# A change to a kernel

A Trainium2 kernel in raw Bass. Each change is traced through the code before it is run; then its result is given, and at the end why.

## The inputs

From the reference program:

~~~python
D_MODEL = 2048
BATCH = 1
SEQ = 512
DEPTH = 1
CHUNK = 64
HEAD_DIM = 128
SWA_Q_HEADS = 8
SWA_KV_HEADS = 2
SWA_GROUP = SWA_Q_HEADS // SWA_KV_HEADS
WINDOW = 128
WINDOW_CHUNKS = WINDOW // CHUNK
FOX_HEADS = 8
Q_BLOCK = 128
ROPE_THETA = 10000.0
D_FF = ((8 * D_MODEL // 3 + 255) // 256) * 256
EPS = 1e-6
NEG_INF = -1e30
SWA_Q_W = SWA_Q_HEADS * HEAD_DIM
SWA_KV_W = SWA_KV_HEADS * HEAD_DIM
FOX_W = FOX_HEADS * HEAD_DIM
IN_WIDTHS = (SWA_Q_W, SWA_KV_W, SWA_KV_W, FOX_W, FOX_W, FOX_W, FOX_HEADS, D_MODEL, D_MODEL)
IN_TOTAL = sum(IN_WIDTHS)
kernel_name = 'hybrid_swa_sink_fox_swiglu_adaln_block'
_drawn_inputs = setup_inputs
def setup_inputs(seed: int = 0) -> dict:
    key = jax.random.key(seed)
    ks = jax.random.split(key, 20)
    L, D = DEPTH, D_MODEL
    def nrm(k, shape, scale):
        return jax.random.normal(k, shape, jnp.float32) * scale
    return {
        'x': nrm(ks[0], (BATCH, SEQ, D), 1.0),
        'c': nrm(ks[1], (BATCH, D), 1.0),
        'w_ada': nrm(ks[2], (L, D, 6 * D), 0.5 * D ** -0.5),
        'b_ada': nrm(ks[3], (L, 6 * D), 0.01),
        'norm1_w': 1.0 + nrm(ks[4], (L, D), 0.02),
        'w_in': nrm(ks[5], (L, D, IN_TOTAL), D ** -0.5),
        'b_forget': 1.0 + nrm(ks[6], (L, FOX_HEADS), 0.5),
        'swa_q_norm_w': 1.0 + nrm(ks[7], (L, HEAD_DIM), 0.02),
        'swa_k_norm_w': 1.0 + nrm(ks[8], (L, HEAD_DIM), 0.02),
        'swa_sinks': nrm(ks[9], (L, SWA_Q_HEADS), 0.5),
        'fox_q_norm_w': 1.0 + nrm(ks[10], (L, HEAD_DIM), 0.02),
        'fox_k_norm_w': 1.0 + nrm(ks[11], (L, HEAD_DIM), 0.02),
        'w_o_swa': nrm(ks[12], (L, SWA_Q_W, D), SWA_Q_W ** -0.5),
        'w_o_fox': nrm(ks[13], (L, FOX_W, D), FOX_W ** -0.5),
        'w_out': nrm(ks[14], (L, D, D), D ** -0.5),
        'norm2_w': 1.0 + nrm(ks[15], (L, D), 0.02),
        'w_ffn_in': nrm(ks[16], (L, D, 2 * D_FF), D ** -0.5),
        'w_ffn_out': nrm(ks[17], (L, D_FF, D), D_FF ** -0.5),
    }
def setup_inputs(seed=0):
    import zlib
    import numpy as np
    out = dict(_drawn_inputs(seed))
    spreads = {}
    factors = {'b_ada': 5.848,
     'norm1_w': 8.0,
     'swa_q_norm_w': 8.0,
     'swa_k_norm_w': 8.0,
     'swa_sinks': 8.0,
     'fox_q_norm_w': 8.0,
     'fox_k_norm_w': 8.0,
     'norm2_w': 8.0}
    for name, (base, spread) in spreads.items():
        noise = np.random.default_rng([zlib.crc32(name.encode()), seed]).standard_normal(out[name].shape)
        drawn = base * np.exp(spread * noise) if base else spread * noise
        out[name] = __import__('jax').numpy.asarray(drawn.astype(out[name].dtype))
    for name, factor in factors.items():
        out[name] = (out[name] * factor).astype(out[name].dtype)
    return out
~~~

## The kernel

This version passes the check below. Parts that the changes do not touch are left out, as marked.

~~~python
from contextlib import ExitStack
import numpy as np
import concourse.bass as bass
from concourse import mybir
P = 128
ALU = mybir.AluOpType
ACT = mybir.ActivationFunctionType
F32 = mybir.dt.float32
F32R = mybir.dt.float32r
D = 2048
S = 512
TB = S // P
KD = D // P
DH = 128
# ... lines 15 to 31 left out
UK = 4
UN = 2 * P
RING = 4
LEAD = 3
GK = 2
G_N = KD // GK
RG = (4, 4, 4, 2, 2)
RG0 = (0, 4, 8, 12, 14)
R_SLOTS = 3
# ... lines 41 to 45 left out
C_R, C_N, C_I = B_R + B_N * (B_I - 1) + B_LAST, 4, D // UN
D_R, D_N, D_I = C_R + C_N * C_I, 8, D // UN // 2
E_R = D_R + D_N * D_I
STEP = KD // UK
# ... lines 50 to 54 left out
C_U = B_U + B_N * (B_I - 1) + B_LAST
D_U = C_U + 2 * C_N * C_I
HB = 2 * P
BLOCKS = 7
# ... lines 59 to 65 stand in the diff
    table = []
    for s in range(PAIRS):
        for g in range(PG):
            table.append((0, g, s, PAIRS))
    for g in range(PG, FG):
        for s in range(PAIRS):
            table.append((1, g, s, PAIRS))
# ... lines 73 to 80 stand in the diff
LAST_C = len(CHUNKS) - 1
Q_BASE = [sum(7 * g[3] for g in GROUPS[:i]) for i in range(NG)]
S_BASE = [sum(g[3] for g in GROUPS[:i]) for i in range(NG)]
STEPS = [(i, idx, d) for i in range(NG) for idx in range(7) for d in range(GROUPS[i][3])]
RING2 = 3
def step_no(i, idx, d):
    return Q_BASE[i] + idx * GROUPS[i][3] + d
def done_no(i, idx):
    return step_no(i, idx, GROUPS[i][3] - 1) + 1
ROWS0 = P + 3 * S + 2 * P
CONST_W = ROWS0 + 2 * S + HQ
def shape_constants():
    half = DH // 2
# ... lines 94 to 108 left out
def build_block(nc, x, c, w_ada, b_ada, norm1_w, w_in, b_forget, swa_q_norm_w, swa_k_norm_w,
                swa_sinks, fox_q_norm_w, fox_k_norm_w, w_o_swa, w_o_fox, w_out, norm2_w,
                w_ffn_in, w_ffn_out, consts, out):
    with ExitStack() as ctx:
        def sem(name):
            return ctx.enter_context(nc.semaphore(name))
        T = 4 * S
        arena_base = (nc.sbuf_base + 31) // 32 * 32
        arena_bytes = nc.sbuf_usable_end - arena_base
        def at(name, offset, cols, dt=F32):
            assert offset + 4 * cols <= arena_bytes, (name, offset, cols)
            return nc.alloc_sbuf_tensor_at(name, [P, cols], dt, offset=arena_base + offset)
        H = 0
        STORE = H + 2 * KD * T
        RAW = STORE + 36 * T
        WHI = RAW + RING * 4 * UK * UN
        WLO = WHI + RING * 4 * UK * UN
        SMALL = WLO + RING * 4 * UK * UN
        ONES = SMALL + 2400
        FORGET = ONES + 4 * P
# ... lines 129 to 157 left out
        mov = at("mov", H, PAIRS * 2 * CW, F32R)
        blocks_of = [at("blocks0", STORE + 24 * T, 8 * HB), at("blocks1", STORE + 28 * T, 8 * HB)]
        ht = at("ht", STORE + 32 * T, 2 * S)
        q12 = [at("q12_0", STORE + 34 * T, 2 * HB, F32R), at("q12_1", FORGET + 9 * T, 2 * HB, F32R)]
        u_stage = at("u_stage", STORE + 28 * T, 2 * CW, F32R)
        w_sum = [at("w_sum0", WHI + 14 * T, 4 * HB), at("w_sum1", FORGET + 7 * T, 4 * HB)]
# ... lines 164 to 179 stand in the diff
        small_all = at("small_all", SMALL, (ONES - SMALL) // 4)
        small, o = {}, 0
        for name, cols in (("ident", P), ("ones", P), ("mod", 6 * KD), ("bada", 6 * KD), ("vec", 52),
# ... lines 183 to 189 left out
        ident, ones, mod, bada, vec = (small[n] for n in ("ident", "ones", "mod", "bada", "vec"))
# ... lines 191 to 230 left out
        bank = [ctx.enter_context(nc.psum_tensor(f"bank{b}", [P, S], F32)) for b in range(8)]
        x_fm = nc.dram_tensor("x_fm", [KD, P, S], F32).ap()
        gate_fm = nc.dram_tensor("gate_fm", [2 * KD, P, S], F32).ap()
        y_fm = nc.dram_tensor("y_fm", [KD, P, S], F32).ap()
        u_fm = nc.dram_tensor("u_fm", [FG, BLOCKS, P, S], F32).ap()
        y_tm = nc.dram_tensor("y_tm", [TB, P, D], F32).ap()
        g2_row = nc.dram_tensor("g2_row", [1, D], F32).ap()
        raw_landed = [sem(f"raw_landed{s}") for s in range(RING)]
# ... lines 239 to 242 left out
        x_landed = [sem(f"x_landed{t}") for t in range(TB)]
        ones_set, vecs_turned, vecs_copied, cact_done = (
            sem("ones_set"), sem("vecs_turned"), sem("vecs_copied"), sem("cact_done"))
        chunk_landed = [sem(f"chunk_landed{j}") for j in range(R_SLOTS)]
        weights_ready = sem("weights_ready")
        g_landed = [sem("g_landed0"), sem("g_landed1")]
        x_squared, r_root, r_ready, diag_ready = (
            sem("x_squared"), sem("r_root"), sem("r_ready"), sem("diag_ready"))
        x_turned, xt_copied, xt_dve, x_spilled, xn_ready, xn_copied = (
            sem("x_turned"), sem("xt_copied"), sem("xt_dve"), sem("x_spilled"), sem("xn_ready"), sem("xn_copied"))
# ... lines 253 to 273 left out
        xr_landed = [sem("xr_landed0"), sem("xr_landed1")]
# ... lines 275 to 277 left out
        e_raw = [sem(f"e_raw{n}") for n in range(RING)]
        sums_done, hi_p, hi_s, lo_p, lo_s = sem("sums_done"), sem("hi_p"), sem("hi_s"), sem("lo_p"), sem("lo_s")
        e_unit, prod_done = sem("e_unit"), sem("prod_done")
        h2_blocks, h2_comb, h2_hi, q_ready = sem("h2_blocks"), sem("h2_comb"), sem("h2_hi"), sem("q_ready")
        ev_act, ev_dve = sem("ev_act"), sem("ev_dve")
        t_ready, h2_hi_t = sem("t_ready"), sem("h2_hi_t")
        sg_done, u_mul, u_comb, u_hi_done, u_ready, u_stored = (
# ... lines 285 to 291 stand in the diff
        w_oa_k = w_o_swa[0].rearrange("(t p) n -> p t n", p=P)
        w_of_k = w_o_fox[0].rearrange("(t p) n -> p t n", p=P)
# ... lines 294 to 297 left out
        out_tb = out[0].rearrange("(t p) n -> t p n", p=P)
        def tile(t, n, width=S):
            if isinstance(n, int):
                return t[:, n * width:(n + 1) * width]
            return t[:, bass.ds(n * width, width)]
# ... lines 303 to 310 left out
        after = {id(a): b for a, b in zip((ph_a, ph_b, ph_c), (ph_b, ph_c, ph_d))}
# ... lines 312 to 351 left out
        def chunk(c):
            w = RG[c // STEP] * P
            slot = c % R_SLOTS * RING * UK * UN
# ... lines 355 to 381 left out
        FIRST_SLOT = {1: 0, 2: 1, 4: 0, 5: 1, 6: 0, 7: 1}
        FIRST_AFTER = {3: 0, 4: 1, 5: 2, 6: 4, 7: 5}
# ... lines 384 to 405 stand in the diff
            if what == "t":
                return sums_done, n + d + 1
            if what == "r":
                return sums_done, n + steps + (d + 1 if d < steps - 1 else steps)
            if what == "q":
                return sums_done, n + 2 * steps + d + 1
            return sums_done, n + 3 * steps + d + 1
        def evicted(i, idx):
            first = sum(1 for g in GROUPS if g[0] == 0)
            if i < first and idx < 3:
                return ev_act, 2 * (FG - PG) + 2 * (3 * i + idx + 1)
# ... lines 417 to 431 stand in the diff
        swa_blocks = [list(range(max(qb - 1, 0), qb + 1)) for qb in range(TB)]
        def starts(blocks):
# ... lines 434 to 444 left out
        def _(sp):
            sp.dma_start(ident[:], consts[:, 0:P]).then_inc(const_landed, 16)
# ... lines 447 to 462 left out
            def load_first(p):
                k0 = p * GK
# ... lines 465 to 504 left out
            def load_gates(i, n):
                for j in range(n):
                    split(B_R + B_N * i + j - RING)
                    c0 = G0 + (j // 4) * D + i * UN
# ... lines 509 to 530 left out
            for v, (part, g, s, steps) in enumerate(UNITS):
                if v >= RING:
                    sp.wait_ge(lo_p, v - RING + 1)
                    if v - RING >= V0:
                        sp.wait_ge(sums_done, 3 * (v - RING - V0 + 1))
                dst = e_raw_slot(v).rearrange("p (k n) -> p k n", k=2)
                for half, c0 in enumerate((DFF + g * HB, g * HB)):
                    sp.dma_start(dst[:, :, half * HB:(half + 1) * HB],
                                 w_fi_k[:, 2 * s:2 * s + 2, c0:c0 + HB]).then_inc(e_raw[v % RING], 16)
            def load_w(i, d, k, n, dst, got):
# ... lines 541 to 591 stand in the diff
                if ks[0] == 0:
                    pe.wait_ge(lo_done, r + 1)
                whi, wlo = unit(w_hi, slot), unit(w_lo, slot)
                for k in ks:
                    if ready is not None:
                        pe.wait_ge(ready, reads(k0 + k))
                    for t, b in enumerate(banks):
# ... lines 599 to 603 left out
                        mm = nc.tensor.matmul(bank[b][:], lhsT=wlo[:, cols], rhs=xh, start=False, stop=last_k)
                if ks[-1] == UK - 1:
                    mm.then_inc(unit_done, 1)
            def cols_of_step(s):
                pe.wait_ge(ada_summed, s + 3)
                pe.wait_ge(col_copied, s + 1)
                for t in range(2):
                    mm = nc.tensor.matmul(bank[4][:, t:t + 1], lhsT=ada_sum[:, t * P:(t + 1) * P],
# ... lines 612 to 839 left out
            def plain_unit(v, g, s):
# ... lines 841 to 843 left out
                for k in range(2):
                    for part in range(2):
                        for t in range(2):
# ... lines 847 to 858 left out
                            else:
# ... lines 860 to 864 left out
                                mm = nc.tensor.matmul(b[:], lhsT=wl, rhs=later[0], start=False, stop=last,
# ... lines 866 to 869 left out
            for v, (part, g, s, steps) in enumerate(UNITS):
# ... lines 871 to 879 left out
                pe.wait_ge(lo_s, v - V0 + 1)
                for idx, (bk, wb, qb) in enumerate(products):
# ... lines 882 to 884 left out
                    for t in range(2):
# ... lines 886 to 892 left out
                        mm = nc.tensor.matmul(dst, lhsT=wl, rhs=xh, start=False, stop=last, skip_group_check=True)
                    if last and idx < BLOCKS - 1:
# ... lines 895 to 902 stand in the diff
                        pe.wait_ge(ev_act, 2 * e + 1 + idx)
# ... lines 904 to 943 stand in the diff
                    x = piece(2 * d + s, u_piece)
# ... lines 945 to 951 stand in the diff
                        mm = nc.tensor.matmul(dst, lhsT=xl, rhs=tile(wh, s), start=False, stop=last, skip_group_check=True)
                mm.then_inc(e_unit, 1)
        @block.scalar
        def _(act):
            def split(ph, i, j, last):
                at_ = ahead(ph, i, j, last)
                if at_ is None:
                    return
                r, slot, use = numbers(*at_)
                act.wait_ge(raw_landed[slot], use * 32 + 32)
                act.wait_ge(unit_done, r - RING + 1)
                ws = numbers(at_[0], 0, at_[2])[0] % RING
                view = [unit(t, s) for t, s in ((w_raw, slot), (w_hi, ws))]
                nc.scalar.activation(view[1], view[0], ACT.Copy).then_inc(hi_done, 1)
# ... lines 966 to 1260 left out
            def evict(g):
# ... lines 1262 to 1265 left out
                nc.scalar.activation(blk(b0, 0, 2), bank[4][:], ACT.Copy).then_inc(ev_act, 1)
# ... lines 1267 to 1270 left out
            def u_high(g):
                act.wait_ge(u_comb, 3 * g + 3)
                if g == 0:
                    act.wait_ge(t_ready, PAIRS)
                else:
                    act.wait_ge(u_stored, 16 * g)
                nc.scalar.activation(u_stage[:].rearrange("p (b h n) -> p b h n", b=BLOCKS, h=2)[:, :, 0, :],
                                     blk(b0, 1, 7).rearrange("p (b n) -> p b n", b=BLOCKS), ACT.Copy).then_inc(u_hi_done, 1)
            def high_2(q):
# ... lines 1280 to 1287 stand in the diff
                    act.wait_ge(e_unit, NV + q - RING2 + 1)
                elif q == 1:
                    act.wait_ge(lo_s, NV - V0)
                else:
                    act.wait_ge(e_unit, NV - 2 if q == 0 else NV - 1)
                nc.scalar.activation(hi_ring[q % RING2][:], source[:], ACT.Copy).then_inc(hi_p, 1)
# ... lines 1294 to 1316 stand in the diff
            for s in range(PAIRS):
                high_p(2 * s + 2)
                if s + 1 < PAIRS:
# ... lines 1320 to 1348 left out
            for q, (i, idx, d) in enumerate(STEPS):
                if q >= RING2:
                    high_2(q)
                if q == RING2:
                    silu(FG - 1)
                if q == RING2 + 3:
# ... lines 1355 to 1362 stand in the diff
            def split(ph, i, j, last):
                at_ = ahead(ph, i, j, last)
                if at_ is None:
                    return
                r, slot, use = numbers(*at_)
# ... lines 1368 to 1370 left out
                v.tensor_tensor(lo, raw, hi.bitcast(F32), ALU.subtract).then_inc(lo_done, 1)
# ... lines 1372 to 1716 left out
            def evict(g, w):
# ... lines 1718 to 1731 left out
                v.tensor_tensor(c21, bank[3][:], c21, ALU.add).then_inc(ev_dve, 1)
                dve.wait_ge(e_unit, w + 1)
                dve.wait_ge(ev_dve, 7 * (g - PG) + 4)
                v.tensor_tensor(c12, bank[2][:], c12, ALU.subtract).then_inc(ev_dve, 1)
            def u_product(g):
                dve.wait_ge(ev_dve, 7 * (g - PG) + 6)
                for t in range(2):
                    dve.wait_ge(sg_done, 2 * g + t + 1)
                    dst = blk(b0, 2 - 2 * t, 2)
                    v.tensor_tensor(dst, blk(b0, 4 + 2 * t, 2), dst, ALU.mult).then_inc(u_mul, 1)
            def u_low(g):
                dve.wait_ge(u_hi_done, g + 1)
                stage = u_stage[:].rearrange("p (b h n) -> p b h n", b=BLOCKS, h=2)
                v.tensor_tensor(stage[:, :, 1, :], blk(b0, 1, 7).rearrange("p (b n) -> p b n", b=BLOCKS),
# ... lines 1746 to 1752 stand in the diff
            def form_t(i, d):
                dve.wait_ge(lo_p, NV + step_no(i, 0, d) + 1)
                dve.wait_ge(*y_landed_2(i, d))
# ... lines 1756 to 1801 stand in the diff
            low_p(1)
            h2_low(0)
            for s in range(PAIRS - 1):
# ... lines 1805 to 1831 left out
            for w in range(V0, NV):
# ... lines 1833 to 1860 left out
                g = ends(w - 4)
                if g is not None and 0 < g < FG:
# ... lines 1863 to 1874 stand in the diff
                if idx == 0 and d and q >= RING2:
                    form_t(i, d - 1)
# ... lines 1877 to 1885 left out
                if q == RING2 + 3:
                    u_low(FG - 1)
                if idx == 2:
# ... lines 1889 to 1900 stand in the diff
            g = nc.gpsimd
            pool.sem_inc(ada_summed, 2 + ADA0_STEPS)
# ... lines 1903 to 1912 left out
            def add_halves(s, accs, s_set):
                pool.wait_ge(ada_mac, s * (STEP * UK) + STEP * UK)
# ... lines 1915 to 1931 left out
            c0 = P + 2 * S
# ... lines 1933 to 1971 left out
            def residuals(i, last):
                for q in range(2):
                    pool.wait_ge(x2_done, 4 * i + 2 * q + 2)
                    pool.dma_start(xr[:, 2 * q * S:(2 * q + 2) * S].rearrange("p (k s) -> p k s", k=2),
                                   x_fm[bass.ds(4 * i + 2 * q, 2)].rearrange("k p s -> p k s")
                                   ).then_inc(xr_landed[q], 16)
                for q in range(2):
# ... lines 1979 to 1983 left out
                    pool.dma_start(y_fm[bass.ds(2 * d, 2)].rearrange("k p s -> p k s"),
                                   x2[:, bass.ds(2 * d * S, 2 * S)].rearrange("p (k s) -> p k s", k=2)
                                   ).then_inc(y_spilled, 16)
# ... lines 1987 to 2005 stand in the diff
                               u_stage[:].bitcast(F32).rearrange("p (b n) -> p b n", b=BLOCKS)).then_inc(u_stored, 16)
# ... lines 2007 to 2079 stand in the diff
def kernel(**inputs):
    import concourse.bacc as bacc
# ... lines 2082 to 2095 left out
~~~

## The check

Each version is built for the chip and then run in the instruction-level simulator with its race detector on. The run must end, and the outputs must be finite and agree with the reference within bounds. A version can fail by a data race, a semaphore race, a deadlock, NaN or inf, wrong values, a read of memory that it has not written, or a refusal by the build. The simulator fills memory that was never written with NaN and refuses most reads of bytes that still belong to an earlier tile.

## Change 1, to the kernel above

~~~diff
--- before.py
+++ after.py
@@ -59,7 +59,7 @@
 CW = BLOCKS * HB
 PAIRS = KD // 2
 FG = DFF // HB
-CHUNKS = (8, 8, 6)
+CHUNKS = (6, 8, 8)
 PG = 2
 V0 = PG * PAIRS
 def ffn_units():
@@ -73,8 +73,11 @@
     return table
 UNITS = ffn_units()
 NV = len(UNITS)
-assert sum(CHUNKS) == FG and CHUNKS[0] == PAIRS and all(n % 2 == 0 for n in CHUNKS)
-PRODUCTS = ((1, "b11", "a"), (3, "t", "c"), (5, "r", "a"), (2, "b21", "b"), (4, "q", "a"), (6, "b22", "c"), (0, "n", "a"))
+assert sum(CHUNKS) == FG and max(CHUNKS) == PAIRS and all(n % 2 == 0 for n in CHUNKS)
+PRODUCTS = ((1, "b11", "a"), (3, "t", "c"), (5, "r", "a"), (6, "b22", "c"), (4, "q", "a"), (2, "b21", "b"), (0, "n", "a"))
+Y11, Y22, Y12, Y21 = range(4)
+ADDED = {0: Y11, 1: Y22, 2: Y12, 3: Y12, 4: Y22, 5: Y11, 6: Y21}
+LAST_OF = {Y12: 3, Y22: 4, Y11: 5, Y21: 6}
 OG = D // (2 * S)
 GROUPS = [(c, n, sum(CHUNKS[:c]), CHUNKS[c] // 2) for c in range(len(CHUNKS)) for n in range(OG)]
 NG = len(GROUPS)
@@ -164,16 +167,14 @@
         w_slot = [at("w_slot0", WHI, 2 * CW, F32R), at("w_slot1", WHI + 7 * T, 2 * CW, F32R),
                   at("w_slot2", FORGET, 2 * CW, F32R)]
         xw = [at(f"xw{d}", RAW + 2 * d * T, 2 * S) for d in range(4)]
-        yw = [at(f"yw{d}", FORGET + (4 + 2 * d) * T if d < 3 else WHI, 2 * S) for d in range(4)]
-        zw = [at(f"zw{d}", (WHI + 2 * T, WHI + 4 * T, STORE + 24 * T, STORE + 26 * T)[d], 2 * S) for d in range(4)]
-        ww = [at(f"ww{d}", STORE + (32 + 2 * d) * T, 2 * S) for d in range(2)]
+        yw = [at(f"yw{d}", FORGET + (4 + 2 * d) * T if d < 3 else STORE + 24 * T, 2 * S) for d in range(4)]
+        zw = [at(f"zw{d}", WHI + 2 * d * T if d < 3 else STORE + 26 * T, 2 * S) for d in range(4)]
         hi_ring = [at(f"hi_ring{d}", (WHI + 8 * T, WHI + 12 * T, FORGET)[d], 2 * S, F32R) for d in range(RING2)]
         lo_ring = [at(f"lo_ring{d}", (WHI + 10 * T, WHI + 14 * T, FORGET + 2 * T)[d], 2 * S, F32R) for d in range(RING2)]
         y_t = [at(f"y_t{d}", (WHI + 6 * T, STORE + 28 * T, STORE + 30 * T)[d], 2 * S) for d in range(3)]
-        g2b = at("g2b", H + 42 * T, D)
-        x2t = [at(f"x2t{d}", H + (46 + 2 * d) * T, 2 * S) for d in range(4)]
-        scaled = at("scaled", H + 54 * T, 2 * S)
-        x2f = [at("x2f0", RAW + 6 * T, 2 * S), at("x2f1", WHI, 2 * S)]
+        x2f = at("x2f", STORE + 32 * T, 2 * S)
+        g2b = [at(f"g2b{d}", STORE + (34 + d) * T, S) for d in range(2)]
+        scaled = yw[0]
         xr = at("xr", STORE + 24 * T, 4 * S)
         sq2 = at("sq2", STORE + 28 * T, 2 * S)
         sumsq = at("sumsq", STORE + 30 * T, S)
@@ -285,7 +286,7 @@
             sem("sg_done"), sem("u_mul"), sem("u_comb"), sem("u_hi_done"), sem("u_ready"), sem("u_stored"))
         mov_landed = [sem(f"mov_landed{n}") for n in range(PAIRS)]
         y_landed = [sem(f"y_landed{n}") for n in range(3)]
-        mov_rest, y_stored, g2_moved = sem("mov_rest"), [sem(f"y_stored{n}") for n in range(3)], sem("g2_moved")
+        y_stored, g2_out, g2_got = [sem(f"y_stored{n}") for n in range(3)], sem("g2_out"), sem("g2_got")
         gate_mul, gated, last_steps, out_stored = sem("gate_mul"), sem("gated"), sem("last_steps"), sem("out_stored")
         w_in_k = w_in[0].rearrange("(t p) n -> p t n", p=P)
         w_ada_k = w_ada[0].rearrange("(t p) n -> p t n", p=P)
@@ -384,22 +385,22 @@
         NORM_BANKS = (0, 1, 2, 3, 5, 6, 7)
         COLS_AMONG = {3: 1, 7: 2, 10: 3, 13: 4}
         FILL = (18, 4, 7, 0, 0)
-        TOKENS = (TB // 2, 0, TB // 2, 0)
-        Y_COLS = (0, 1, 1, 0)
+        TOKENS = {Y11: TB // 2, Y22: 0, Y12: TB // 2, Y21: 0}
+        Y_COLS = {Y11: 0, Y22: 1, Y12: 1, Y21: 0}
         PAIR_A, PAIR_B, PAIR_C = ((7, 0), (3, 2)), (5, 1), (6, 4)
         def pair(i, name):
             return {"a": PAIR_A[i % 2], "b": PAIR_B, "c": PAIR_C}[name]
         def piece(s, q):
             return mov[:, s * 2 * CW + q * 2 * HB:s * 2 * CW + (q + 1) * 2 * HB]
         def x_landed_2(i, d):
-            return e_raw[d], 32 * NV // RING + 16 * (i + 1)
+            before = sum(1 for g in GROUPS[:i] if g[3] > d)
+            return e_raw[d], 32 * NV // RING + 16 * (before + 1)
         def y_landed_2(i, d):
-            return raw_landed[d], 32 * ((D_U + 2 * D_N * D_I) // RING) + 16 * (i + 1)
-        def z_landed_2(i, d):
-            return x_landed[d], 16 * (i + 2)
-        def w_landed_2(i, d):
-            m = S_BASE[i] + d
-            return g_landed[m % 2], 32 * (G_N // 2) + 16 * (m // 2 + 1)
+            before = sum(1 for g in GROUPS[:i] if g[3] > d)
+            return raw_landed[d], 32 * ((D_U + 2 * D_N * D_I) // RING) + 16 * (before + 1)
+        def z_landed_2(i, d, half):
+            before = sum(1 for g in GROUPS[:i] if g[3] > d)
+            return x_landed[d], 16 * (2 * before + half + 2)
         def formed(i, what, d):
             n = 3 * (NV - V0) + 4 * S_BASE[i]
             steps = GROUPS[i][3]
@@ -417,15 +418,33 @@
             if i < first:
                 return ev_dve, 7 * (FG - PG) + 2 * (4 * i + idx - 2)
             return ev_dve, 7 * (FG - PG) + 2 * (4 * first + 7 * (i - first) + idx + 1)
-        def y_place(r, dram):
-            i, e = divmod(r, 4)
+        def y_place(i, e, dram):
             n0 = (GROUPS[i][1] * 2 + Y_COLS[e]) * S
             return dram[TOKENS[e]:TOKENS[e] + 2, :, n0:n0 + S].rearrange("t p n -> p t n")
-        def landed_no(r):
-            return 16 * (r // 3 - (3, 3, 2)[r % 3] + 1)
-        def gated_no(r):
-            m = r - 4 * (NG - OG)
-            return m + 1 if m < 4 * OG - 2 else {4 * OG - 1: 4 * OG - 1, 4 * OG - 2: 4 * OG}[m]
+        def y_slot(i, e):
+            if e in (Y12, Y21):
+                return 2, 2 * i + (e == Y21)
+            return (i + (e == Y22)) % 2, i
+        def y_at(i, e):
+            return y_t[y_slot(i, e)[0]]
+        def y_free(i, e):
+            slot, use = y_slot(i, e)
+            return y_stored[slot], 16 * use
+        def y_got(i, e):
+            slot, use = y_slot(i, e)
+            return y_landed[slot], 16 * (use - (2 * OG if slot == 2 else OG) + 1)
+        def gated_no(i, e):
+            return 4 * (i - NG + OG) + (Y12, Y22, Y11, Y21).index(e) + 1
+        def turns(i, idx, d):
+            if i == NG - 1 and (idx, d) == (6, GROUPS[i][3] - 1):
+                return [(i, Y21)]
+            if d:
+                return []
+            if i == NG - 1 and idx == 0:
+                return [(i - 1, Y21)]
+            return [(i, e) for e, at_ in ((Y12, 3), (Y22, 4), (Y11, 6)) if idx == at_]
+        def residual_got(i, e):
+            return chunk_landed[0], 32 * len(range(0, STEP * len(RG), R_SLOTS)) + 16 * gated_no(i, e)
         def two(t):
             return t[:].rearrange("p (t n) -> p t n", t=2)
         fox_blocks = [list(range(qb + 1)) for qb in range(TB)]
@@ -541,51 +560,47 @@
                 c, g, p0, steps = GROUPS[i]
                 t0, c0 = 2 * (p0 + 2 * d) + k, (2 * g + n) * S
                 sp.dma_start(two(dst), w_fo_k[:, t0:t0 + 3:2, c0:c0 + S]).then_inc(got, 16)
-            def load_b21(i, d):
-                m = S_BASE[i] + d
-                if m >= 2:
-                    before = (i, d - 2) if d >= 2 else (i - 1, GROUPS[i - 1][3] - 2 + d)
-                    sp.wait_ge(*formed(before[0], "n", before[1]))
-                elif m == 0:
-                    sp.wait_ge(u_stored, 16 * FG)
-                load_w(i, d, 1, 0, ww[m % 2], g_landed[m % 2])
-            for d in range(4):
+            def load_b21(i):
+                for d in range(GROUPS[i][3]):
+                    sp.wait_ge(lo_p, NV + step_no(i, 3, d) + 1)
+                    load_w(i, d, 1, 0, zw[d], x_landed[d])
+            for d in range(GROUPS[0][3]):
                 sp.wait_ge(lo_p, NV - RING + d + 1)
                 sp.wait_ge(sums_done, 3 * (NV - RING + d - V0 + 1))
                 load_w(0, d, 0, 0, xw[d], e_raw[d])
-            for d in range(4):
-                if d in (0, 3):
-                    sp.wait_ge(e_unit, NV - 1 if d == 0 else NV)
+            sp.wait_ge(e_unit, NV - 1)
+            for d in range(GROUPS[0][3]):
                 load_w(0, d, 0, 1, yw[d], raw_landed[d])
-            for d in range(4):
-                if d == 2:
+            sp.wait_ge(e_unit, NV)
+            for d in range(GROUPS[0][3]):
+                load_w(0, d, 1, 1, zw[d], x_landed[d])
+            load_b21(0)
+            for i in range(1, NG):
+                new = range(GROUPS[i - 1][3], GROUPS[i][3])
+                if new:
                     sp.wait_ge(u_ready, FG)
-                load_w(0, d, 1, 1, zw[d], x_landed[d])
-            load_b21(0, 0)
-            load_b21(0, 1)
-            for i in range(NG):
-                for d in range(2, GROUPS[i][3]):
-                    load_b21(i, d)
-                if i + 1 == NG:
-                    break
-                for d in range(GROUPS[i + 1][3]):
-                    sp.wait_ge(lo_p, NV + step_no(i, 4, d) + 1)
-                    load_w(i + 1, d, 0, 1, yw[d], raw_landed[d])
-                for d in range(GROUPS[i + 1][3]):
-                    sp.wait_ge(lo_p, NV + step_no(i, 5, d) + 1)
-                    load_w(i + 1, d, 1, 1, zw[d], x_landed[d])
-                for d in range(GROUPS[i + 1][3]):
-                    sp.wait_ge(lo_p, NV + step_no(i, 6, d) + 1)
-                    load_w(i + 1, d, 0, 0, xw[d], e_raw[d])
-                for d in range(2):
-                    load_b21(i + 1, d)
-            c0 = (GROUPS[NG - 1][1] * 2 + Y_COLS[3]) * S
+                    sp.wait_ge(lo_p, NV)
+                    sp.wait_ge(sums_done, 3 * (NV - V0))
+                for d in range(GROUPS[i][3]):
+                    if d not in new:
+                        sp.wait_ge(lo_p, NV + step_no(i - 1, 4, d) + 1)
+                    load_w(i, d, 0, 1, yw[d], raw_landed[d])
+                for d in range(GROUPS[i][3]):
+                    if d not in new:
+                        sp.wait_ge(*formed(i - 1, "n", d))
+                    load_w(i, d, 1, 1, zw[d], x_landed[d])
+                for d in range(GROUPS[i][3]):
+                    if d not in new:
+                        sp.wait_ge(lo_p, NV + step_no(i - 1, 6, d) + 1)
+                    load_w(i, d, 0, 0, xw[d], e_raw[d])
+                load_b21(i)
+            c0 = (GROUPS[NG - 1][1] * 2 + Y_COLS[Y21]) * S
             for t in range(2):
                 sp.wait_ge(last_steps, 3 + t)
-                sp.dma_start(out_tb[TOKENS[3] + t][:, c0:c0 + S], tile(y_t[(4 * NG - 1) % 3], t)).then_inc(out_stored, 16)
+                sp.dma_start(out_tb[TOKENS[Y21] + t][:, c0:c0 + S], tile(y_at(NG - 1, Y21), t)).then_inc(out_stored, 16)
             sp.wait_ge(out_stored, 16 * 2)
-            for d in range(3):
-                sp.wait_ge(y_stored[d], 16 * len(range(d, 4 * NG - 1, 3)))
+            for slot, uses in enumerate((NG, NG, 2 * NG - 1)):
+                sp.wait_ge(y_stored[slot], 16 * uses)
         @block.tensor
         def _(pe):
             def gemm(r, slot, hi, lo, k0, banks, first, last, ready=None, reads=None, ks=range(UK)):
@@ -895,8 +910,8 @@
                         mm.then_inc(prod_done, 1)
                 mm.then_inc(e_unit, 1)
             def banks_free(i, idx):
-                if idx in (2, 4, 5, 6):
-                    pe.wait_ge(*evicted(i, {2: 0, 4: 2, 5: 1, 6: 4}[idx]))
+                if idx in (2, 3, 4, 6):
+                    pe.wait_ge(*evicted(i, {2: 0, 3: 1, 4: 2, 6: 4}[idx]))
                 elif i == 0:
                     e = FG - 1 - PG
                     if idx < 2:
@@ -904,40 +919,47 @@
                     if idx:
                         pe.wait_ge(ev_dve, 7 * e + (3 if idx == 1 else 2))
                 elif idx:
-                    pe.wait_ge(*evicted(i - 1, {1: 5, 3: 3}[idx]))
+                    pe.wait_ge(*evicted(i - 1, {1: 3, 5: 5}[idx]))
+                    if idx == 5 and GROUPS[i][0] == LAST_C:
+                        pe.wait_ge(gated, gated_no(i, Y12))
                 elif i == 1:
                     pe.wait_ge(ev_dve, 7 * (FG - PG))
                 else:
                     pe.wait_ge(*evicted(i - 2, 6))
                     if i == NG - 1:
-                        pe.wait_ge(xt_copied, 2 * TB + 4)
+                        pe.wait_ge(gated, gated_no(i - 1, Y11))
+            def spare(i, e):
+                return PAIR_B if e in (Y12, Y21) else PAIR_A[(i + 1) % 2]
             def turn_residual(i, e):
-                m = 4 * (i - NG + OG) + e
-                spare = PAIR_A[(i + 1) % 2]
-                if e == 0:
+                if e == Y12:
+                    pe.wait_ge(*evicted(i - 1, 5))
+                    if i > NG - OG:
+                        pe.wait_ge(gated, gated_no(i - 1, Y21))
+                elif e == Y22:
                     pe.wait_ge(*evicted(i - 1, 6))
+                elif e == Y11:
+                    pe.wait_ge(gated, gated_no(i, Y22))
                 else:
-                    pe.wait_ge(xt_copied, 2 * TB + m)
-                pe.wait_ge(xr_landed[m % 2], 16 * (D_I + m // 2 + 1))
+                    pe.wait_ge(*evicted(i, 5))
+                pe.wait_ge(*residual_got(i, e))
                 for t in range(2):
                     for k in range(4):
-                        mm = nc.tensor.transpose(bank[spare[t]][:, k * P:(k + 1) * P],
-                                                 x2f[m % 2][:, k * HB + t * P:k * HB + (t + 1) * P], ident[:])
+                        mm = nc.tensor.transpose(bank[spare(i, e)[t]][:, k * P:(k + 1) * P],
+                                                 x2f[:, k * HB + t * P:k * HB + (t + 1) * P], ident[:])
                 mm.then_inc(x_turned, 1)
             for q, (i, idx, d) in enumerate(STEPS):
                 c, n, p0, steps = GROUPS[i]
                 u_piece, _, name = PRODUCTS[idx]
+                if c == LAST_C:
+                    for j, e in turns(i, idx, d):
+                        turn_residual(j, e)
                 if d == 0:
                     banks_free(i, idx)
-                    if c > 0 and n == 0:
-                        pe.wait_ge(mov_landed[idx], 16 * (c + 1))
-                    if c == LAST_C and 2 <= idx < 6:
-                        turn_residual(i, idx - 2)
+                    if c > 0 and n == 0 or i == 0 and idx >= 3:
+                        pe.wait_ge(mov_landed[idx], 16 * (c + (2 if 3 <= idx < CHUNKS[0] else 1)))
                 if i == 0 and idx == 0:
                     pe.wait_ge(mov_landed[2 * d], 16)
                     pe.wait_ge(mov_landed[2 * d + 1], 16)
-                if i == 0 and idx == 1 and d == steps - 1:
-                    pe.wait_ge(mov_rest, 32)
                 pe.wait_ge(lo_p, NV + q + 1)
                 wh, wl = hi_ring[q % RING2], lo_ring[q % RING2]
                 for s in range(2):
@@ -945,7 +967,7 @@
                     for t in range(2):
                         xh, xl = x[:, t * P:(t + 1) * P], x[:, HB + t * P:HB + (t + 1) * P]
                         dst = bank[pair(i, name)[t]][:]
-                        first = d == 0 and s == 0 and idx in (0, 1, 3)
+                        first = d == 0 and s == 0 and idx in (0, 1, 5)
                         last = d == steps - 1 and s == 1
                         nc.tensor.matmul(dst, lhsT=xh, rhs=tile(wh, s), start=first, stop=False, skip_group_check=True)
                         nc.tensor.matmul(dst, lhsT=xh, rhs=tile(wl, s), start=False, stop=False, skip_group_check=True)
@@ -1280,8 +1302,8 @@
                 i, idx, d = STEPS[q]
                 m = S_BASE[i] + d
                 source, ready = {"b11": (xw[d], x_landed_2(i, d)), "t": (xw[d], formed(i, "t", d)),
-                                 "r": (xw[d], formed(i, "r", d)), "b21": (ww[m % 2], w_landed_2(i, d)),
-                                 "q": (yw[d], formed(i, "q", d)), "b22": (zw[d], z_landed_2(i, d)),
+                                 "r": (xw[d], formed(i, "r", d)), "b21": (zw[d], z_landed_2(i, d, 1)),
+                                 "q": (yw[d], formed(i, "q", d)), "b22": (zw[d], z_landed_2(i, d, 0)),
                                  "n": (xw[d], formed(i, "n", d))}[PRODUCTS[idx][1]]
                 act.wait_ge(*ready)
                 if q >= RING2:
@@ -1294,23 +1316,24 @@
             def begin_y(i, idx):
                 if GROUPS[i][0] or idx >= 3:
                     return
-                r = 4 * i + (0, 1, 2)[idx]
                 act.wait_ge(e_unit, NV + done_no(i, idx))
-                if r >= 3:
-                    act.wait_ge(y_stored[r % 3], 16 * (r // 3))
-                elif r:
+                if i:
+                    act.wait_ge(*y_free(i, ADDED[idx]))
+                elif idx:
                     act.wait_ge(u_stored, 16 * FG)
                 for t in range(2):
-                    nc.scalar.activation(tile(y_t[r % 3], t), bank[pair(i, PRODUCTS[idx][2])[t]][:], ACT.Copy
+                    nc.scalar.activation(tile(y_at(i, ADDED[idx]), t), bank[pair(i, PRODUCTS[idx][2])[t]][:], ACT.Copy
                                          ).then_inc(ev_act, 1)
-            def copy_residual(i, e):
-                m = 4 * (i - NG + OG) + e
-                act.wait_ge(x_turned, 4 * TB + m + 1)
-                if m >= 4:
-                    act.wait_ge(gated, m - 3)
-                for t in range(2):
-                    op = nc.scalar.activation(tile(x2t[m % 4], t), bank[PAIR_A[(i + 1) % 2][t]][:], ACT.Copy)
-                op.then_inc(xt_copied, 1)
+            def load_residual(i, e):
+                n = gated_no(i, e)
+                if n == 1:
+                    act.wait_ge(u_stored, 16 * FG)
+                else:
+                    act.wait_ge(x_turned, 4 * TB + n - 1)
+                k0 = (GROUPS[i][1] * 2 + Y_COLS[e]) * 4
+                act.dma_start(x2f[:].rearrange("p (k n) -> p k n", k=4),
+                              y_fm[k0:k0 + 4, :, TOKENS[e] * P:TOKENS[e] * P + HB].rearrange("k p n -> p k n")
+                              ).then_inc(residual_got(i, e)[0], 16)
             high_p(1)
             h2_block(0)
             h2_high(0)
@@ -1355,8 +1378,13 @@
                     u_high(FG - 1)
                 if d == 2 and (idx or i):
                     begin_y(*((i, idx - 1) if idx else (i - 1, 6)))
-                if GROUPS[i][0] == LAST_C and d == 0 and idx >= 3:
-                    copy_residual(i, idx - 3)
+                if i == NG - OG and idx == 0 and d == 0:
+                    load_residual(i, Y12)
+                if GROUPS[i][0] == LAST_C and d == GROUPS[i][3] - 1:
+                    for j, e in turns(i, idx, 0):
+                        n = gated_no(j, e)
+                        if n < 4 * OG:
+                            load_residual(NG - OG + n // 4, (Y12, Y22, Y11, Y21)[n % 4])
         @block.vector
         def _(dve):
             v = nc.vector
@@ -1746,7 +1774,7 @@
                                 stage[:, :, 0, :].bitcast(F32), ALU.subtract).then_inc(u_ready, 1)
             def low_2(q):
                 i, idx, d = STEPS[q]
-                source = {"b21": ww[(S_BASE[i] + d) % 2], "q": yw[d], "b22": zw[d]}.get(PRODUCTS[idx][1], xw[d])
+                source = {"b21": zw[d], "q": yw[d], "b22": zw[d]}.get(PRODUCTS[idx][1], xw[d])
                 dve.wait_ge(hi_p, NV + q + 1)
                 v.tensor_tensor(lo_ring[q % RING2][:], source[:], hi_ring[q % RING2][:].bitcast(F32), ALU.subtract
                                 ).then_inc(lo_p, 1)
@@ -1756,46 +1784,58 @@
                 v.tensor_tensor(xw[d][:], yw[d][:], xw[d][:], ALU.subtract).then_inc(sums_done, 1)
             def form_r(i, d):
                 dve.wait_ge(lo_p, NV + step_no(i, 1, d) + 1)
-                dve.wait_ge(*z_landed_2(i, d))
+                dve.wait_ge(*z_landed_2(i, d, 0))
                 v.tensor_tensor(xw[d][:], zw[d][:], xw[d][:], ALU.add).then_inc(sums_done, 1)
             def form_q(i, d):
                 dve.wait_ge(*formed(i, "t", d))
                 v.tensor_tensor(yw[d][:], zw[d][:], yw[d][:], ALU.add).then_inc(sums_done, 1)
             def form_n(i, d):
-                dve.wait_ge(lo_p, NV + step_no(i, 3, d) + 1)
-                v.tensor_tensor(xw[d][:], ww[(S_BASE[i] + d) % 2][:], xw[d][:], ALU.subtract).then_inc(sums_done, 1)
+                dve.wait_ge(lo_p, NV + step_no(i, 5, d) + 1)
+                v.tensor_tensor(xw[d][:], zw[d][:], xw[d][:], ALU.subtract).then_inc(sums_done, 1)
             def add_y(i, idx):
-                e = {0: 0, 1: 1, 2: 2, 3: 0, 4: 1, 5: 2, 6: 3}[idx]
-                r, c = 4 * i + e, GROUPS[i][0]
+                e, c = ADDED[idx], GROUPS[i][0]
                 if c == 0 and idx < 3:
                     return
                 dve.wait_ge(e_unit, NV + done_no(i, idx))
-                if c == 0 and idx < 6:
-                    dve.wait_ge(*evicted(i, e))
-                elif c == 0:
-                    if r >= 3:
-                        dve.wait_ge(y_stored[r % 3], 16 * (r // 3))
-                elif idx in (0, 1, 2, 6):
-                    dve.wait_ge(y_landed[r % 3], landed_no(r))
+                if idx in (3, 4, 5):
+                    dve.wait_ge(*evicted(i, {3: 2, 4: 1, 5: 0}[idx]))
+                elif c:
+                    dve.wait_ge(*y_got(i, e))
                 else:
-                    dve.wait_ge(*evicted(i, e))
+                    dve.wait_ge(*y_free(i, e))
                 for t in range(2):
-                    y, src = tile(y_t[r % 3], t), bank[pair(i, PRODUCTS[idx][2])[t]][:]
+                    y, src = tile(y_at(i, e), t), bank[pair(i, PRODUCTS[idx][2])[t]][:]
                     if c == 0 and idx == 6:
                         v.tensor_copy(y, src).then_inc(ev_dve, 1)
                     else:
                         v.tensor_tensor(y, src, y, ALU.add).then_inc(ev_dve, 1)
+            def gate_2(i, e):
+                if (i, e) == (NG - 1, Y21):
+                    dve.wait_ge(*y_got(i, e))
+                else:
+                    dve.wait_ge(*evicted(i, LAST_OF[e]))
+                dve.wait_ge(g2_got, 16 * (2 * (i - NG + OG) + Y_COLS[e] + 1))
+                v.tensor_tensor(two(y_at(i, e)), two(y_at(i, e)), g2b[Y_COLS[e]][:, None, :].to_broadcast([P, 2, S]),
+                                ALU.mult).then_inc(gate_mul, 1)
+            def add_residual(i, e):
+                dve.wait_ge(gate_mul, gated_no(i, e))
+                dve.wait_ge(x_turned, 4 * TB + gated_no(i, e))
+                for t in range(2):
+                    b = (PAIR_B if e in (Y12, Y21) else PAIR_A[(i + 1) % 2])[t]
+                    op = v.tensor_tensor(tile(y_at(i, e), t), bank[b][:], tile(y_at(i, e), t), ALU.add)
+                op.then_inc(gated, 1)
             def add_last():
                 i = NG - 1
-                g2 = g2b[:, (GROUPS[i][1] * 2 + Y_COLS[3]) * S:(GROUPS[i][1] * 2 + Y_COLS[3] + 1) * S]
+                add_residual(i, Y11)
+                gate_2(i, Y21)
+                add_residual(i, Y21)
                 dve.wait_ge(e_unit, NV + done_no(i, 6))
-                dve.wait_ge(g2_moved, 32)
                 for t in range(2):
-                    v.tensor_tensor(tile(scaled, t), bank[pair(i, "a")[t]][:], g2, ALU.mult).then_inc(last_steps, 1)
-                dve.wait_ge(gated, gated_no(4 * NG - 1))
+                    v.tensor_tensor(tile(scaled, t), bank[pair(i, "a")[t]][:], g2b[0][:], ALU.mult).then_inc(last_steps, 1)
+                dve.wait_ge(gated, gated_no(i, Y21))
                 for t in range(2):
                     dve.wait_ge(last_steps, t + 1)
-                    y = tile(y_t[(4 * NG - 1) % 3], t)
+                    y = tile(y_at(i, Y21), t)
                     v.tensor_tensor(y, tile(scaled, t), y, ALU.add).then_inc(last_steps, 1)
             h2_scale(0, 0)
             h2_scale(0, 1)
@@ -1863,12 +1903,13 @@
                     u_low(g)
             for q, (i, idx, d) in enumerate(STEPS):
                 last_d = GROUPS[i][3] - 1
+                if q == RING2:
+                    form_t(0, 0)
                 if q >= RING2:
                     low_2(q)
                 if q == RING2:
+                    form_t(0, 1)
                     u_product(FG - 1)
-                    form_t(0, 0)
-                    form_t(0, 1)
                 if q == RING2 + 1:
                     dve.wait_ge(u_mul, 2 * FG)
                     comb_first(b0, u_comb, 3 * (FG - 1))
@@ -1889,12 +1930,18 @@
                     if d == 0:
                         form_r(i, last_d)
                     form_q(i, d)
-                if idx == 3 and d:
+                if idx == 5 and d:
                     form_n(i, d - 1)
-                if idx == 4 and d == 0:
+                if idx == 6 and d == 0:
                     form_n(i, last_d)
-                if d == 2 and (idx or i):
-                    add_y(*((i, idx - 1) if idx else (i - 1, 6)))
+                j, before = (i, idx - 1) if idx else (i - 1, 6)
+                if d == 2 and j >= 0:
+                    add_y(j, before)
+                if j >= 0 and GROUPS[j][0] == LAST_C and before >= 3 and d == last_d:
+                    gate_2(j, ADDED[before])
+                j, before = (i, idx - 2) if idx >= 2 else (i - 1, idx + 5)
+                if j >= 0 and GROUPS[j][0] == LAST_C and before >= 3 and d == 0:
+                    add_residual(j, ADDED[before])
             add_last()
         @block.gpsimd
         def _(pool):
@@ -1987,19 +2034,16 @@
             each(pool, D_I, residuals)
             pool.wait_ge(mod_ready, 3 * KD + 1)
             pool.dma_start(g2_row.rearrange("a (k p) -> p (a k)", p=P), mod[:, 5 * KD:6 * KD],
-                           allow_slow_non_contiguous=True).then_inc(g2_moved, 16)
+                           allow_slow_non_contiguous=True).then_inc(g2_out, 16)
             def load_first_mov(s):
                 pool.wait_ge(e_unit, NV - PAIRS + s + 1)
                 dst = mov[:, s * 2 * CW:(s + 1) * 2 * CW].bitcast(F32).rearrange("p (b n) -> p b n", b=BLOCKS)
                 src = u_fm[s].rearrange("b p n -> p b n")
-                if s < PAIRS - 1:
-                    pool.dma_start(dst, src).then_inc(mov_landed[s], 16)
-                else:
-                    b = PRODUCTS[0][0]
-                    pool.dma_start(dst[:, b:b + 1], src[:, b:b + 1]).then_inc(mov_landed[s], 16)
-                    for k in range(b):
-                        pool.dma_start(dst[:, k:k + 1], src[:, k:k + 1]).then_inc(mov_rest, 16)
-                    pool.dma_start(dst[:, b + 1:BLOCKS], src[:, b + 1:BLOCKS]).then_inc(mov_rest, 16)
+                pool.dma_start(dst[:, 1:6:2], src[:, 1:6:2]).then_inc(mov_landed[s], 16)
+            def load_mov(c, idx):
+                size, p0, b = CHUNKS[c], sum(CHUNKS[:c]), PRODUCTS[idx][0]
+                dst = mov[:, 0:size * 2 * CW].bitcast(F32).rearrange("p (s b n) -> p s b n", s=size, b=BLOCKS)[:, :, b, :]
+                pool.dma_start(dst, u_fm[p0:p0 + size, b].rearrange("s p n -> p s n")).then_inc(mov_landed[idx], 16)
             def store_u(k):
                 pool.wait_ge(u_ready, k + 1)
                 pool.dma_start(u_fm[k].rearrange("b p n -> p b n"),
@@ -2007,73 +2051,45 @@
             for k in range(FG - 2):
                 store_u(k)
             pool.wait_ge(u_stored, 16 * CHUNKS[0])
-            for s in range(PAIRS):
+            for s in range(CHUNKS[0]):
                 load_first_mov(s)
                 if s == 3:
                     store_u(FG - 2)
+            pool.wait_ge(e_unit, NV + done_no(0, 0))
+            load_mov(0, 3)
+            load_mov(0, 4)
             store_u(FG - 1)
-            def load_y(r):
-                if r >= 4 * NG:
+            load_mov(0, 5)
+            load_mov(0, 6)
+            def load_y(i, e):
+                if i >= NG:
                     return
-                pool.wait_ge(y_stored[r % 3], 16 * (r // 3))
-                if GROUPS[r // 4][0]:
-                    pool.dma_start(two(y_t[r % 3]), y_place(r, y_tm)).then_inc(y_landed[r % 3], 16)
-            def load_mov(c, idx):
-                size, p0, b = CHUNKS[c], sum(CHUNKS[:c]), PRODUCTS[idx][0]
-                pool.wait_ge(e_unit, NV + done_no(OG * c - 1, idx))
-                dst = mov[:, 0:size * 2 * CW].bitcast(F32).rearrange("p (s b n) -> p s b n", s=size, b=BLOCKS)[:, :, b, :]
-                pool.dma_start(dst, u_fm[p0:p0 + size, b].rearrange("s p n -> p s n")).then_inc(mov_landed[idx], 16)
-            def load_residual(m):
-                if m >= 4 * OG:
-                    return
-                r = 4 * (NG - OG) + m
-                i, e = divmod(r, 4)
-                if m >= 2:
-                    pool.wait_ge(x_turned, 4 * TB + m - 1)
-                k0 = (GROUPS[i][1] * 2 + Y_COLS[e]) * 4
-                pool.dma_start(x2f[m % 2][:].rearrange("p (k n) -> p k n", k=4),
-                               y_fm[k0:k0 + 4, :, TOKENS[e] * P:TOKENS[e] * P + HB].rearrange("k p n -> p k n")
-                               ).then_inc(xr_landed[m % 2], 16)
-            def scale_add(r):
-                i, e = divmod(r, 4)
-                m, last = r - 4 * (NG - OG), r == 4 * NG - 1
-                n0 = (GROUPS[i][1] * 2 + Y_COLS[e]) * S
-                if last:
-                    pool.wait_ge(y_landed[r % 3], landed_no(r))
-                else:
-                    pool.wait_ge(*evicted(i, 3 + e))
-                pool.wait_ge(g2_moved, 32)
-                y = two(y_t[r % 3])
-                nc.gpsimd.tensor_tensor(y, y, g2b[:, n0:n0 + S][:, None, :].to_broadcast([P, 2, S]), ALU.mult
-                                        ).then_inc(gate_mul, 1)
-                pool.wait_ge(xt_copied, 2 * TB + m + 1)
-                pool.wait_ge(gate_mul, gated_no(r))
-                nc.gpsimd.tensor_tensor(y, y, two(x2t[m % 4]), ALU.add).then_inc(gated, 1)
+                pool.wait_ge(*y_free(i, e))
+                if GROUPS[i][0]:
+                    pool.dma_start(two(y_at(i, e)), y_place(i, e, y_tm)).then_inc(y_got(i, e)[0], 16)
+            def load_g2(i, half):
+                n0 = (GROUPS[i][1] * 2 + half) * S
+                pool.dma_start(g2b[half][:], g2_row[:, n0:n0 + S].to_broadcast([P, S])).then_inc(g2_got, 16)
+            pool.wait_ge(g2_out, 16)
+            for half in range(2):
+                load_g2(NG - OG, half)
             for i, (c, n, p0, steps) in enumerate(GROUPS):
-                if c == LAST_C and n == 0:
-                    pool.wait_ge(g2_moved, 16)
-                    pool.wait_ge(lo_p, NV + step_no(i - 1, 6, 3) + 1)
-                    pool.dma_start(g2b[:], g2_row.to_broadcast([P, D])).then_inc(g2_moved, 16)
-                    load_residual(0)
-                    load_residual(1)
                 for idx in range(7):
                     if n == OG - 1 and c < LAST_C:
+                        pool.wait_ge(e_unit, NV + done_no(i, idx))
                         load_mov(c + 1, idx)
-                    if c == LAST_C and 2 <= idx <= 5:
-                        load_residual(4 * (i - NG + OG) + idx)
-                    r = 4 * i + idx - 3
-                    if idx < 3 or r == 4 * NG - 1:
+                    e = ADDED[idx]
+                    if idx < 3 or (i, e) == (NG - 1, Y21):
                         continue
                     if c < LAST_C:
                         pool.wait_ge(*evicted(i, idx))
-                        pool.dma_start(y_place(r, y_tm), two(y_t[r % 3])).then_inc(y_stored[r % 3], 16)
+                        pool.dma_start(y_place(i, e, y_tm), two(y_at(i, e))).then_inc(y_free(i, e)[0], 16)
                     else:
-                        if r == 4 * NG - 2:
-                            scale_add(4 * NG - 1)
-                        scale_add(r)
-                        pool.wait_ge(gated, gated_no(r))
-                        pool.dma_start(y_place(r, out_tb), two(y_t[r % 3])).then_inc(y_stored[r % 3], 16)
-                    load_y(r + 3)
+                        pool.wait_ge(gated, gated_no(i, e))
+                        pool.dma_start(y_place(i, e, out_tb), two(y_at(i, e))).then_inc(y_free(i, e)[0], 16)
+                    load_y(*{Y12: (i, Y21), Y22: (i + 1, Y11), Y11: (i + 1, Y22), Y21: (i + 1, Y12)}[e])
+                    if c == LAST_C and n + 1 < OG and e in (Y22, Y21):
+                        load_g2(i + 1, Y_COLS[e])
 _INS = ["x", "c", "w_ada", "b_ada", "norm1_w", "w_in", "b_forget", "swa_q_norm_w", "swa_k_norm_w",
         "swa_sinks", "fox_q_norm_w", "fox_k_norm_w", "w_o_swa", "w_o_fox", "w_out", "norm2_w",
         "w_ffn_in", "w_ffn_out"]
~~~

### Trace

1. Hunks in order.
- CHUNKS becomes (6, 8, 8); PRODUCTS swaps b21 and b22; ADDED and LAST_OF name the four outputs.
- Buffers: yw3 goes to STORE+24T, zw3 stays at +26T; ww goes; x2f is at STORE+32T; g2b becomes two rows at STORE+34T and +35T; scaled aliases yw[0].
- Semaphores: g2_out and g2_got replace g2_moved; mov_rest goes.
- Helpers: x/y/z_landed_2 count by steps; y_slot, y_free, y_got, turns and residual_got (on chunk_landed[0]) are new.
- SP: weight loads are regrouped, and b21 reuses zw.
- PE: banks_free changes; residuals are transposed into spare banks.
- ACT: loads residuals by DMA. DVE: gate_2 and add_residual are new; add_residual reads PSUM directly.
- Pool: load_first_mov takes blocks 1, 3, 5; load_mov(0, 3..6) and load_g2 are new, and load_y now takes (i, e).

2. Numbers. T = 2048 bytes, FG = 22, NV = 176. GROUPS steps are 3, 3, 4, 4, 4, 4; NG = 6; Q_BASE is 0, 21, 42, 70, 98, 126. mov is 8·3584·4 = 56T, ending at STORE+24T. u_stage is 3584·4 = 14336 bytes = 7T, so STORE+28T to STORE+35T. The STORE area ends at +36T.

3. mov_landed. Does every wait have its own count? load_first_mov gives 16 to slots 0..5. load_mov(0, 3..6) brings 3, 4, 5 to 32 and 6 to 16. PE at i = 0 waits `16 * (c + (2 if 3 <= idx < CHUNKS[0] else 1))`: 32, 32, 32, 16. At c = 1 it waits 32 for 0..2, 48 for 3..5, 32 for 6, matching one more load each. Blocks 1, 3, 5 are the pieces of idx 0, 1, 2, and 6, 4, 2, 0 are loaded later, so every block has a writer. The early waits of 16 on slots 3..5 precede e_unit NV+3, which gates load_mov(0, 3).

4. Banks. idx 0, 2, 4, 6 use pair a, idx 1 and 3 pair c, idx 5 pair b. `first` at 0, 1, 5 opens each pair. idx 2, 3, 4, 6 wait for eviction of 0, 1, 2, 4, so the running sums stay the same ones. Pair b at idx 5 of the last chunk waits `gated_no(i, Y12)`, whose residual was transposed there at idx 3.

5. Can that wait lock? DVE runs add_y(i, 3) at idx 4, d = 2, gate_2 at idx 4, last d, and add_residual at idx 5, d = 0, after low_2 of that step. low_2 needs high_2, which needs e_unit NV+q-2, already reached with PE stopped before step q. It proceeds. Y22 goes to the other pair a after evicted(i-1, 6) and is freed by gated at idx 6, d = 0. Y11 follows it there. For i = 5, idx 0, PE waits for gated(4, Y11), done by DVE at that same d = 0 after gate_2 at (4, 6, 3). No cycle appears.

6. x2f. ACT loads Y12 at group 4, idx 0 behind u_stored 16·22. Each later load waits x_turned of the one before: n = 1, 2, 3 at idx 3, 4, 6 of group 4, n = 4 at group 5 idx 0, and so on to n = 7, which loads (5, Y21). The final transpose is at (5, 6, 3), after evicted(5, 5) from d = 2. Eight loads meet eight waits. Who orders the y_fm spills before ACT's reads is in lines left out.

7. y_t slots. Y11 and Y22 alternate slots 0 and 1; Y12 and Y21 share slot 2. load_y(i+1, Y11) waits y_stored[(i+1)%2] ≥ 16(i+1), the store of Y22 of group i just issued. y_got for (5, Y21) is 16·(11-4+1) = 128, the eighth slot-2 load since group 2. The three final counts, 6, 6 and 11 uses, agree with the stores issued.

8. Weights. zw holds b22 and then b21: b21 waits lo_p of idx 3, and DVE issues form_r and form_q before that low_2. Next group's b22 waits formed "n". z counts 16·(2·before+half+2) give 32 and 48 for group 0. For d = 3, first at group 2, SP waits u_ready 22 for blocks0, and lo_p and sums_done for RAW+6T. The initial WHI loads wait e_unit NV. form_t(0, 0) now stands before low_2(3), as it must, since step 3 is already the "t" product.

9. g2b's first load. What last owned STORE+34T? u_stage block 6, by the seven 2048-byte blocks, lies exactly at STORE+34T to +35T, which is g2b[0]. The pool queue reads:
`load_mov(0, 4)`, `store_u(FG - 1)`, `load_mov(0, 5)`, `load_mov(0, 6)`, `pool.wait_ge(g2_out, 16)`, `load_g2(NG - OG, half)`.
store_u(21) waits u_ready 22 and issues a DMA that reads all seven blocks of u_stage, u_stored += 16. load_mov has no wait inside it now; its wait moved to the caller and is absent for these two. g2_out was raised by the small DMA issued right after residuals, so it says nothing about the store.

10. Is there any other order between them? ACT waits u_stored 352 in begin_y(0, 1) and in load_residual, but pool waits for neither before load_g2. The first such chain reaching pool is evicted(0, 3) inside the later loop, after both load_g2 calls. So a DMA writes g2b[0] while the store's read of block 6 may still be running.

11. Does the shared issuing queue order them? The Trainium skill's DMA page says descriptors in one queue of one engine start in order and are pipelined, and that a later descriptor's completion shows only that the earlier one finished reading; nothing orders DMAs across the 16 engines. The author's load_y waits y_stored before refilling a slot from the same queue. The completion semaphore is the order to use, and here it is missing. The finding is a write-after-read conflict on 2048 bytes per partition, whose result could also spoil u_fm[21] block 6.

12. g2_got. Could a wait be met by the wrong load? Group 4 asks 32 first (Y12) and 16 later (Y11). Group 5's half 1 comes at 48 after gated Y22, half 0 at 64 after gated Y21; Y12 there waits 64. All earlier needs are covered. g2b[1] at +35T lies beyond u_stage.

13. Operands. add_residual takes one PSUM input and one SBUF input; gate_2 takes two SBUF inputs, all starting at partition 0. Legal. scaled on yw[0] is written after its last low_2.

14. Weighing. Counts, banks and locks closed. The one fault left is load_g2 into STORE+34T without u_stored 16·22. It holds on the printed order of the pool queue; the doubt is whether the detector takes two DMAs of one queue as ordered for a read followed by a write. The forecast is a data race reported on g2b0 against u_stage, before any value is compared.

Verdict before the run: it fails with a data race (chance of passing: 27 in 100).

### Result

The version passed the check. It also gave the right result on a Trainium2 chip.

## Why change 1 passed

A near version deadlocked:

~~~text
DeadlockException: Deadlock detected!
simulate(): machine quiescent with 8 timeline(s) still parked — deadlock:
  Core 0: PL waits for DVE, DVE waits for ACT, ACT waits for PE, PE waits for PL.
  The program has branches, so an instruction said to be still to come may never run.
  Core 0: PL is stuck at I-26084 (DMACopy, kernel.py:2086): ev_dve (Sem220) is 146 and must be >= 148. DVE I-24989 (TensorCopy, kernel.py:1809) would add 1, but comes 8 instructions after I-24976, where DVE is stuck; 63 more instructions would add to it.
[cut]
~~~

From that version to this one:

~~~diff
--- before.py
+++ after.py
@@ -957,5 +957,5 @@
                     banks_free(i, idx)
                     if c > 0 and n == 0 or i == 0 and idx >= 3:
-                        pe.wait_ge(mov_landed[idx], 16 * (c + (1 if idx < 3 else 2)))
+                        pe.wait_ge(mov_landed[idx], 16 * (c + (2 if 3 <= idx < CHUNKS[0] else 1)))
                 if i == 0 and idx == 0:
                     pe.wait_ge(mov_landed[2 * d], 16)
~~~

The easiest place to break was the count that PE awaits for group 0. `load_first_mov` gives `mov_landed` slots 0 to 5 a first 16, because CHUNKS[0] = 6. `load_mov(0, 3)` to `load_mov(0, 6)` then bring slots 3, 4 and 5 to 32, but slot 6 only to 16. The line `16 * (c + (2 if 3 <= idx < CHUNKS[0] else 1))` asks 32, 32, 32 and 16.

The near version's `(1 if idx < 3 else 2)` asks 32 of slot 6. The next increment there is `load_mov(1, 6)`, which Pool issues only in group 1. The message fits: Pool waits for ev_dve ≥ 148, which is `evicted(0, 6)`, 7·20 + 2·4. It stands at 146, the value after idx 5. The missing TensorCopy is `add_y(0, 6)`; DVE waits for ACT, ACT for PE, and PE for Pool. The message does not name PE's semaphore, but the one line that differs changes no wait except slot 6's, and with it changed the run ends.

The deciding rule comes from the code: a wait may ask only for increments issued without it.

The blamed `load_g2` follows the store's read on one queue. The simulator accepted that and the chip's result was right.

The trace in hindsight. Step 11 went wrong, and with it the finding of steps 9 and 10 and the forecast of step 14. It stated that a later descriptor's completion shows that "the earlier one finished reading", then set this aside with "nothing orders DMAs across the 16 engines". The hazard was a read followed by a write, exactly what the first half covers. What was not checked is whether both transfers put a partition on the same engine. `store_u(FG - 1)` and `load_g2` both go out from Pool and span 128 partitions on the SBUF side; the DMA page's descriptor swizzle gives each partition that a 128-partition transfer writes a fixed engine, and the store's reads are likely split alike. So the read and the write of one partition of block 6 likely share an engine and queue. The missing `u_stored` wait is real, but the run reported no race. The `y_stored` waits before `load_y` were read as proof of need, which they are not.

Step 3 recounts correctly and closed the real risk; the last of its 32, 32, 32, 16 is the number the near version breaks. Steps 4, 5, 7, 8 and 12 hold on recount.

To carry over. When a chunk size shrinks below the number of per-product semaphores, recount each slot's first increments against its first wait. For a write issued after a read on the same DMA queue, check whether each partition stays on one engine before calling it a race.
